# A change to a kernel

A Trainium2 kernel in Tile for eight cores. Each change is traced through the code before it is run; then its result is given, and at the end why.

## The reference

~~~python
import math
import jax, jax.numpy as jnp
from jax import lax
import numpy as np
D_MODEL = 1024
BATCH = 1
SEQ = 256
DEPTH = 1
DEC_BATCH = 1
DEC_SEQ = 2048
PAST_LEN = 128
EPS = 1e-6
POOL_WINDOWS = (2, 4, 8, 16)
POOL_GROUPS = len(POOL_WINDOWS)
POOL_WIDTH = D_MODEL
POOL_GDIM = POOL_WIDTH // POOL_GROUPS
FOUR_GROUPS = 4
FOUR_WIDTH = D_MODEL // 2
FOUR_GDIM = FOUR_WIDTH // FOUR_GROUPS
ATTN_HEADS = 4
ATTN_WIDTH = D_MODEL // 2
HEAD_DIM = ATTN_WIDTH // ATTN_HEADS
N_MEM = 256
N_BRANCH = 3
IN_SPLITS = (POOL_WIDTH, POOL_WIDTH, FOUR_WIDTH, FOUR_WIDTH, ATTN_WIDTH, ATTN_WIDTH, N_BRANCH * D_MODEL)
IN_WIDTH = sum(IN_SPLITS)
kernel_name = "gated_pool_fourier_memxattn_encoder"
def rmsnorm(x, g):
    xf = x.astype(jnp.float32)
    r = lax.rsqrt(jnp.mean(xf * xf, axis=-1, keepdims=True) + EPS)
    return (xf * r * g.astype(jnp.float32)).astype(x.dtype)
def split_cols(z):
    offs = np.cumsum(IN_SPLITS)[:-1]
    return jnp.split(z, offs, axis=-1)
def pool_mixer(u, w_grp, scale):
    B, S, _ = u.shape
    ug = u.reshape(B, S, POOL_GROUPS, POOL_GDIM).astype(jnp.float32)
    cs = jnp.concatenate([jnp.zeros((B, 1, POOL_GROUPS, POOL_GDIM), jnp.float32), jnp.cumsum(ug, axis=1)], axis=1)
    t = np.arange(S)
    outs = []
    for g, w in enumerate(POOL_WINDOWS):
        half = w // 2
        lo = np.clip(t - half, 0, S)
        hi = np.clip(t + half, 0, S)
        cnt = jnp.asarray((hi - lo).astype(np.float32))[None, :, None]
        csg = cs[:, :, g]
        win_sum = jnp.take(csg, jnp.asarray(hi), axis=1) - jnp.take(csg, jnp.asarray(lo), axis=1)
        outs.append(win_sum / cnt - ug[:, :, g])
    p = jnp.stack(outs, axis=2).astype(u.dtype)
    y = jnp.einsum('bsgc,gcd->bsgd', p, w_grp).reshape(B, S, POOL_WIDTH)
    return y * scale
def fourier_mixer(u, w_grp):
    B, S, _ = u.shape
    uh = u.reshape(B, S, FOUR_GROUPS, FOUR_GDIM).astype(jnp.float32)
    f = jnp.fft.fftn(uh, axes=(1, 3), norm='ortho').real.astype(u.dtype)
    return jnp.einsum('bsgc,gcd->bsgd', f, w_grp).reshape(B, S, FOUR_WIDTH)
def memory_xattn(q, mem_n, w_kv):
    B, S, _ = q.shape
    kv = mem_n @ w_kv
    k, v = jnp.split(kv, 2, axis=-1)
    qh = q.reshape(B, S, ATTN_HEADS, HEAD_DIM)
    kh = k.reshape(B, N_MEM, ATTN_HEADS, HEAD_DIM)
    vh = v.reshape(B, N_MEM, ATTN_HEADS, HEAD_DIM)
    s = jnp.einsum('bshd,bmhd->bhsm', qh, kh).astype(jnp.float32) * (1.0 / math.sqrt(HEAD_DIM))
    p = jax.nn.softmax(s, axis=-1).astype(vh.dtype)
    o = jnp.einsum('bhsm,bmhd->bshd', p, vh)
    return o.reshape(B, S, ATTN_WIDTH)
def trunk(x, mem, norm_in, norm_mem, w_in, w_pool_grp, pool_scale, w_four_grp, w_kv,
          w_pool_out, w_four_out, w_attn_out, b_gate, w_o, norm_f):
    for l in range(DEPTH):
        xn = rmsnorm(x, norm_in[l])
        mn = rmsnorm(mem, norm_mem[l])
        pv, pg, fv, fg, q, ag, mg = split_cols(xn @ w_in[l])
        ya = (pool_mixer(pv, w_pool_grp[l], pool_scale[l]) * jax.nn.silu(pg)) @ w_pool_out[l]
        yb = (fourier_mixer(fv, w_four_grp[l]) * jax.nn.silu(fg)) @ w_four_out[l]
        yc = (memory_xattn(q, mn, w_kv[l]) * jax.nn.silu(ag)) @ w_attn_out[l]
        ga, gb, gc = jnp.split(jax.nn.sigmoid(mg + b_gate[l]), N_BRANCH, axis=-1)
        merged = ga * ya + gb * yb + gc * yc
        x = x + merged @ w_o[l]
    return rmsnorm(x, norm_f)
def setup_float32(seed: int = 0) -> dict:
    key = jax.random.key(0)
    ks = jax.random.split(key, 20)
    f32 = jnp.float32
    nrm = lambda k, shp, s: jax.random.normal(k, shp, f32) * s
    return {
        'x_prompt': nrm(ks[0], (BATCH, SEQ, D_MODEL), 1.0),
        'x_sample': nrm(ks[1], (DEC_BATCH, DEC_SEQ, D_MODEL), 1.0),
        'mem_prompt': nrm(ks[2], (BATCH, N_MEM, D_MODEL), 1.0),
        'mem_sample': nrm(ks[3], (DEC_BATCH, N_MEM, D_MODEL), 1.0),
        'norm_in': 1.0 + nrm(ks[4], (DEPTH, D_MODEL), 0.05),
        'norm_mem': 1.0 + nrm(ks[5], (DEPTH, D_MODEL), 0.05),
        'w_in': nrm(ks[6], (DEPTH, D_MODEL, IN_WIDTH), D_MODEL ** -0.5),
        'w_pool_grp': nrm(ks[7], (DEPTH, POOL_GROUPS, POOL_GDIM, POOL_GDIM), POOL_GDIM ** -0.5),
        'pool_scale': 1.0 + nrm(ks[8], (DEPTH, POOL_WIDTH), 0.05),
        'w_four_grp': nrm(ks[9], (DEPTH, FOUR_GROUPS, FOUR_GDIM, FOUR_GDIM), FOUR_GDIM ** -0.5),
        'w_kv': nrm(ks[10], (DEPTH, D_MODEL, 2 * ATTN_WIDTH), D_MODEL ** -0.5),
        'w_pool_out': nrm(ks[11], (DEPTH, POOL_WIDTH, D_MODEL), POOL_WIDTH ** -0.5),
        'w_four_out': nrm(ks[12], (DEPTH, FOUR_WIDTH, D_MODEL), FOUR_WIDTH ** -0.5),
        'w_attn_out': nrm(ks[13], (DEPTH, ATTN_WIDTH, D_MODEL), ATTN_WIDTH ** -0.5),
        'b_gate': nrm(ks[14], (DEPTH, N_BRANCH * D_MODEL), 0.1),
        'w_o': nrm(ks[15], (DEPTH, D_MODEL, D_MODEL), D_MODEL ** -0.5),
        'norm_f': 1.0 + nrm(ks[16], (D_MODEL,), 0.05),
    }
def reference_float32(x_prompt, x_sample, mem_prompt, mem_sample, norm_in, norm_mem, w_in, w_pool_grp,
              pool_scale, w_four_grp, w_kv, w_pool_out, w_four_out, w_attn_out, b_gate, w_o, norm_f):
    y_prompt = trunk(x_prompt, mem_prompt, norm_in, norm_mem, w_in, w_pool_grp, pool_scale, w_four_grp,
                     w_kv, w_pool_out, w_four_out, w_attn_out, b_gate, w_o, norm_f)
    y_sample = trunk(x_sample, mem_sample, norm_in, norm_mem, w_in, w_pool_grp, pool_scale, w_four_grp,
                     w_kv, w_pool_out, w_four_out, w_attn_out, b_gate, w_o, norm_f)
    return (y_prompt, y_sample)
_drawn_inputs = setup_float32
def setup_float32(seed=0):
    import zlib
    import numpy as np
    out = dict(_drawn_inputs(seed))
    spreads = {}
    factors = {'norm_mem': 8.0, 'pool_scale': 4.466, 'b_gate': 4.364}
    for name, (base, spread) in spreads.items():
        noise = np.random.default_rng([zlib.crc32(name.encode()), seed]).standard_normal(out[name].shape)
        drawn = base * np.exp(spread * noise) if base else spread * noise
        out[name] = __import__('jax').numpy.asarray(drawn.astype(out[name].dtype))
    for name, factor in factors.items():
        out[name] = (out[name] * factor).astype(out[name].dtype)
    return out
def setup_inputs():
    return {k: jnp.asarray(v).astype(jnp.bfloat16) for k, v in setup_float32(0).items()}
def reference(**inputs):
    out = reference_float32(**{k: v.astype(jnp.float32) for k, v in inputs.items()})
    return jax.tree.map(lambda v: v.astype(jnp.bfloat16), out)
~~~

## The kernel

This version passes the check below.

~~~python
from contextlib import ExitStack
import numpy as np
import ml_dtypes
import concourse.bass as bass
from concourse import mybir
from concourse.expressions import smax, smin
from concourse.libnrt import PhysicalAddress, logical_to_physical_core_id
from concourse.replica_groups import get_dma_mask_from_physical
BF = mybir.dt.bfloat16
F32 = mybir.dt.float32
ALU = mybir.AluOpType
ACT = mybir.ActivationFunctionType
AX = mybir.AxisListType
GROUPS = [list(range(8))]
NP_BF = ml_dtypes.bfloat16
EPS = 1e-6
WIN = (2, 4, 8, 16)
CA, CP, CB = 0, 128, 160
NT = 288
def input_shard_spec():
    s = ("core_a", "core_b", "hbm")
    return {"mem_prompt": (None, s, None), "mem_sample": (None, s, None)}
def _selection_tables():
    out = np.zeros((8, 113, 81), np.float32)
    for r in range(8):
        row = {}
        for o, base in ((0, max(128 * r - 8, 0)), (32, min(1912 - 128 * r, 1904))):
            for s in range(2):
                for q in range(16):
                    row.setdefault(base + 128 * s + q, o + 16 * s + q)
        a, b = 128 * r, 1920 - 128 * r
        for c, t in enumerate([*range(a - 8, a), *range(a + 128, a + 136), *range(b - 8, b), *range(b + 128, b + 136)]):
            if 0 <= t < 2048:
                out[r, row[t], c] = 1
        base = min(max(32 * r - 8, 0), 208)
        for c in range(48):
            t = 32 * r - 8 + c
            if 0 <= t < 256:
                out[r, 64 + t - base, 32 + c] = 1
        out[r, 112 if r == 0 else row[b + 128], 80] = 1
    return out.astype(NP_BF)
def _pair_table():
    p = np.arange(128)
    return np.concatenate([(p[:, None] % n == p[None, :] % n).astype(np.float32) for n in (64, 32)], axis=1)
def _dft_tables():
    S = 2048
    sc = 0.5 / np.sqrt(S * 128.0)
    t = np.arange(1024)
    out = np.zeros((8, 128, 8, 2, 130), np.float32)
    alt = np.zeros((8, 1, 130), np.float32)
    for r in range(8):
        s = 128 * r + np.arange(129)
        ang = 2 * np.pi * ((t[:, None] * s[None, :]) % S) / S
        c, n = np.cos(ang) * sc, np.sin(ang) * sc
        c[0] = (s % 2 == 0) * sc
        n[0] = 0
        out[r, :, :, 0, :129] = c.reshape(8, 128, 129).transpose(1, 0, 2)
        out[r, :, :, 1, :129] = n.reshape(8, 128, 129).transpose(1, 0, 2)
        alt[r, 0, :129] = (s % 2 == 1) * sc
    SP = 256
    scp = 0.5 / np.sqrt(SP * 128.0)
    tp = np.zeros((8, 128, 2, 64), np.float32)
    R, q = np.meshgrid(np.arange(8), np.arange(16), indexing="ij")
    for r in range(8):
        s = 32 * r + np.arange(32)
        for i in range(2):
            tok = (32 * R + 16 * i + q).reshape(-1)
            ang = 2 * np.pi * ((tok[:, None] * s[None, :]) % SP) / SP
            tp[r, :, i, :32] = np.cos(ang) * scp
            tp[r, :, i, 32:] = np.sin(ang) * scp
    return out.astype(NP_BF), alt.astype(NP_BF), tp.astype(NP_BF)
def _channel_table():
    k = np.arange(128)
    ang = 2 * np.pi * ((k[:, None] * k[None, :]) % 128) / 128
    return np.concatenate([np.cos(ang), np.sin(ang)], axis=1).astype(NP_BF)
def _count_table():
    out = np.zeros((8, 4, NT), np.float32)
    for r in range(8):
        toks = [(CA, 128 * r + np.arange(128), 2048), (CP, 32 * r + np.arange(32), 256),
                (CB, 1920 - 128 * r + np.arange(128), 2048)]
        for g, w in enumerate(WIN):
            for c0, t, S in toks:
                cnt = np.clip(t + w // 2, 0, S) - np.clip(t - w // 2, 0, S)
                out[r, g, c0:c0 + len(t)] = 1.0 / cnt
    return out
def kernel(tc, ins, outs):
    nc = tc.nc
    PEe, DV, AC, PO, SY = nc.tensor, nc.vector, nc.scalar, nc.gpsimd, nc.sync
    ORDERED = {mybir.EngineType.PE, mybir.EngineType.Activation, mybir.EngineType.DVE}
    selt = nc.inline_tensor(_selection_tables(), name="c_sel")
    dft, alt, dftp = _dft_tables()
    dftt = nc.inline_tensor(dft, name="c_dft")
    altt = nc.inline_tensor(alt, name="c_alt")
    dftpt = nc.inline_tensor(dftp, name="c_dftp")
    chant = nc.inline_tensor(_channel_table(), name="c_chan")
    cntt = nc.inline_tensor(_count_table(), name="c_cnt")
    identt = nc.inline_tensor(np.eye(128, dtype=np.float32).astype(NP_BF), name="c_ident")
    pairt = nc.inline_tensor(_pair_table(), name="c_pair")
    xs_in, xp_in = ins["x_sample"], ins["x_prompt"]
    w_in = ins["w_in"]
    with ExitStack() as es:
        cst = es.enter_context(tc.sbuf_pool(name="cst", bufs=1))
        wr = es.enter_context(tc.sbuf_pool(name="wr", bufs=8))
        act = es.enter_context(tc.sbuf_pool(name="act", bufs=1))
        tmp = es.enter_context(tc.sbuf_pool(name="tmp", bufs=3))
        early_stack = ExitStack()
        ear = early_stack.enter_context(tc.sbuf_pool(name="early", bufs=1))
        psp = es.enter_context(tc.psum_pool(name="ps", bufs=8))
        def ps(dt=F32):
            return psp.tile([128, 512 if dt == F32 else 1024], dt, tag="ps", name="ps")
        def wslot():
            return wr.tile([128, 8, 512], BF, tag="w", name="w")
        def wtile(src, nk=8, after=None):
            t = wslot()
            v = t[:] if nk == 8 else t[:].rearrange("p k n -> p (k n)").rearrange("p (k n) -> p k n", k=nk)
            d = SY.dma_start(out=v, in_=src.rearrange("(k p) n -> p k n", p=128))
            if after is not None:
                tc.add_manual_dep(d.ins, after.ins.name, mybir.DependencyInfo(mybir.DependencyClass.Sync, mybir.DependencyReason.DATA),
                                  reason="load behind the exchange")
            return v
        def win(c, after=None):
            return wtile(w_in[0, :, c * 512:(c + 1) * 512], after=after)
        xA = ear.tile([128, 1024], BF, name="xA")
        xB = ear.tile([128, 1024], BF, name="xB")
        xH = ear.tile([113, 1024], BF, name="xH")
        xP = ear.tile([32, 1024], BF, name="xP")
        mem = ear.tile([64, 1024], BF, name="mem")
        sel = ear.tile([113, 81], BF, name="sel")
        ident = cst.tile([128, 128], BF, name="ident")
        vrow = ear.tile([48, 128], BF, name="vrow")
        epst = cst.tile([128, 1], F32, name="epst")
        warm = ear.tile([128, 512], BF, name="warm")
        sq0 = cst.tile([128, 1], F32, name="sq0")
        DV.memset(epst[:], EPS)
        DV.memset(warm[:], 0.0)
        eps4 = cst.tile([128, 1], F32, name="eps4")
        DV.memset(eps4[:], 4 * EPS)
        w_pg0 = wslot()
        v_pg0 = w_in[0, :, 1024:1536].rearrange("(k p) n -> p k n", p=128)
        pid = SY.partition_id()
        AC.dma_start(out=w_pg0[:, 0:2, :], in_=v_pg0[:, 0:2, :])
        apid = AC.partition_id()
        AC.dma_start(out=xP[:], in_=xp_in[0, bass.ds(apid * 32, 32), :])
        SY.dma_start(out=xA[:], in_=xs_in[0, bass.ds(pid * 128, 128), :])
        SY.dma_start(out=xB[:], in_=xs_in[0, bass.ds(1920 - pid * 128, 128), :])
        PO.dma_start(out=vrow[0:8, :], in_=ins["norm_in"][0, :].rearrange("(k p) -> k p", p=128))
        PO.dma_start(out=ident[:], in_=identt[:, :])
        AC.activation(sq0[:], epst[:], ACT.Sqrt)
        for k in (2, 5):
            SY.dma_start(out=w_pg0[:, k:k + 3, :], in_=v_pg0[:, k:k + 3, :])
        SY.dma_start(out=xH[64:112, :], in_=xp_in[0, bass.ds(smin(smax(pid * 32 - 8, 0), 208), 48), :])
        ab = smax(pid * 128 - 8, 0)
        bb = smin(1912 - pid * 128, 1904)
        for s in range(2):
            SY.dma_start(out=xH[16 * s:16 * s + 16, :], in_=xs_in[0, bass.ds(ab + 128 * s, 16), :])
            SY.dma_start(out=xH[32 + 16 * s:48 + 16 * s, :], in_=xs_in[0, bass.ds(bb + 128 * s, 16), :])
        PO.dma_start(out=xH[112:113, :], in_=xs_in[0, 1024:1025, :])
        SY.dma_start(out=sel[:], in_=selt[bass.ds(pid, 1), :, :].rearrange("o p c -> (o p) c"))
        for nm, a, b in (("norm_mem", 8, 16), ("pool_scale", 16, 24), ("b_gate", 24, 48)):
            PO.dma_start(out=vrow[a:b, :], in_=ins[nm][0, :].rearrange("(k p) -> k p", p=128))
        SY.dma_start(out=mem[0:32, :], in_=ins["mem_prompt"][0, :, :])
        SY.dma_start(out=mem[32:64, :], in_=ins["mem_sample"][0, :, :])
        w_pg = [w_pg0, win(3)]
        w_q = win(6)
        w_ag = win(7)
        w_pv = [win(0), win(1)]
        cnt = ear.tile([128, 4, NT], F32, name="cnt")
        SY.dma_start(out=cnt[:], in_=cntt[bass.ds(pid, 1), :, :].rearrange("o g t -> (o g t)").partition_broadcast(128))
        w_k = wtile(ins["w_kv"][0, :, 0:512])
        w_v = wtile(ins["w_kv"][0, :, 512:1024])
        w_fv = win(4)
        w_fg = win(5)
        wg = ear.tile([128, 4, 2, 256], BF, name="wg")
        SY.dma_start(out=wg[:], in_=ins["w_pool_grp"][0].rearrange("g (i p) d -> p g i d", p=128))
        wfg = ear.tile([128, 4, 128], BF, name="wfg")
        SY.dma_start(out=wfg[:], in_=ins["w_four_grp"][0].rearrange("g p d -> p g d"))
        chan = ear.tile([128, 256], BF, name="chan")
        SY.dma_start(out=chan[:], in_=chant[:, :])
        DT = ear.tile([128, 8, 2, 130], BF, name="DT")
        SY.dma_start(out=DT[:], in_=dftt[bass.ds(pid, 1)].rearrange("o p r k s -> (o p) r k s"))
        AT = ear.tile([1, 130], BF, name="AT")
        SY.dma_start(out=AT[:], in_=altt[bass.ds(pid, 1)].rearrange("o p s -> (o p) s"))
        TP = ear.tile([128, 2, 64], BF, name="TP")
        SY.dma_start(out=TP[:], in_=dftpt[bass.ds(pid, 1)].rearrange("o p i s -> (o p) i s"))
        startup = tc.manual_schedule(engines=ORDERED)
        startup.__enter__()
        wps, vps = ps(), ps()
        for i in range(14):
            if i == 12:
                PEe.matmul(vps[:, 0:8], lhsT=vrow[0:8, :], rhs=ident[0:8, 0:8], start=True, stop=True)
            PEe.matmul(wps[:], lhsT=warm[:, 0:128], rhs=warm[:], start=True, stop=True)
        def square_sums(src, T, nm, n=512):
            qa, r = (ear.tile([T, 1], F32, name=f"q{i}{nm}") for i in range(2))
            ja = tmp.tile([128, 1024], BF, tag="ja", name="ja", bufs=3)
            if n:
                AC.activation(ja[0:T, 0:n], src[:, 0:n], ACT.Square, scale=1.0 / 32, accum_out=qa[:])
            if n == 1024:
                return qa, None, r
            qb = ear.tile([T, 1], F32, name=f"q2{nm}")
            DV.scalar_tensor_tensor(ja[0:T, n:1024], src[:, n:1024], 1.0 / 1024, src[:, n:1024], op0=ALU.mult, op1=ALU.mult,
                                    accum_out=qb[:])
            if n == 0:
                return qb, None, r
            DV.tensor_scalar(qb[:], qb[:], EPS, None, op0=ALU.add)
            return qa, qb, r
        def root(q, T):
            AC.activation(q[2][:], q[0][:], ACT.Sqrt, bias=(epst[0:T, :] if q[1] is None else q[1][:]))
        def scale_rows(src, q):
            DV.reciprocal(q[2][:], q[2][:])
            DV.tensor_scalar(src[:], src[:], q[2][:], None, op0=ALU.mult)
        vec = cst.tile([128, 8], F32, name="vec")
        xt = act.tile([128, 8, NT], BF, name="xt")
        xh = ear.tile([128, 8, 82], BF, name="xh")
        xs = ear.tile([128, 8, 336], BF, name="xs")
        def transposes(src, d, n):
            ts = []
            for h in range(2):
                t = ps()
                for kk in range(4):
                    k = 4 * h + kk
                    PEe.matmul(t[:, kk * n:(kk + 1) * n], lhsT=src[:, k * 128:(k + 1) * 128], rhs=d, start=True, stop=True)
                ts.append(t[:, 0:4 * n].rearrange("p (k c) -> p k c", k=4))
            return ts
        qA = square_sums(xA, 128, "A")
        qP = square_sums(xP, 32, "P", n=1024)
        qB = square_sums(xB, 128, "B", n=256)
        root(qA, 128)
        root(qP, 32)
        root(qB, 128)
        DV.reciprocal(qA[2][:], qA[2][:])
        DV.reciprocal(qP[2][:], qP[2][:])
        DV.tensor_scalar(xA[:], xA[:], qA[2][:], None, op0=ALU.mult)
        AC.activation(xP[:, 0:512], xP[:, 0:512], ACT.Copy, scale=qP[2][:])
        DV.tensor_copy(vec[:], vps[:, 0:8])
        scale_rows(xB, qB)
        DV.tensor_scalar(xP[:, 512:1024], xP[:, 512:1024], qP[2][:], None, op0=ALU.mult)
        tk = [ps() for _ in range(8)]
        for src, n, c0 in ((xA, 128, CA), (xB, 128, CB), (xP, 32, CP)):
            for k in range(8):
                PEe.matmul(tk[k][:, c0:c0 + n], lhsT=src[:, k * 128:(k + 1) * 128], rhs=ident[0:n, 0:n], start=True, stop=True)
        for k in range(8):
            if k % 2 == 0:
                AC.activation(xt[:, k, :], tk[k][:, 0:NT], ACT.Copy, scale=vec[:, k:k + 1])
            else:
                DV.tensor_scalar(xt[:, k, :], tk[k][:, 0:NT], vec[:, k:k + 1], None, op0=ALU.mult)
        qH = square_sums(xH, 113, "H", n=1024)
        root(qH, 113)
        qM = square_sums(mem, 64, "M", n=1024)
        root(qM, 64)
        scale_rows(xH, qH)
        def halos():
            for h, t in enumerate(transposes(xH, sel[:], 81)):
                DV.tensor_tensor(xh[:, 4 * h:4 * h + 4, 0:81], t, vec[:, 4 * h:4 * h + 4].unsqueeze(2).to_broadcast([128, 4, 81]), op=ALU.mult)
        fp = ear.tile([128, 2, 8, 128], BF, name="fp")
        def fold(i, op):
            DV.tensor_tensor(fp[:, i, :, 1:128], xt[:, :, CA + 1:CA + 128], xt[:, :, CB + 127:CB:-1], op=op)
            DV.tensor_tensor(fp[:, i, :, 0:1], xt[:, :, CA:CA + 1], xh[:, :, 80:81], op=op)
        def segment(s, c0):
            DV.tensor_copy(xs[:, :, 144 * s + 8:144 * s + 136], xt[:, :, c0:c0 + 128])
            DV.tensor_copy(xs[:, :, 144 * s:144 * s + 8], xh[:, :, 16 * s:16 * s + 8])
            DV.tensor_copy(xs[:, :, 144 * s + 136:144 * s + 144], xh[:, :, 16 * s + 8:16 * s + 16])
        fills = [None, None, halos, lambda: scale_rows(mem, qM), lambda: DV.tensor_copy(xs[:, :, 288:336], xh[:, :, 32:80]),
                 lambda: segment(0, CA), lambda: segment(1, CB), lambda: fold(0, ALU.add), None, lambda: fold(1, ALU.subtract)]
        def proj(w, m):
            t = ps()
            for k in range(8):
                PEe.matmul(t[:, 0:NT], lhsT=w[:, k, m * 128:(m + 1) * 128], rhs=xt[:, k, :], start=k == 0, stop=k == 7)
            return t
        def silu2(dst, t):
            th = tmp.tile([128, NT], F32, tag="th", name="th")
            AC.activation(th[:], t[:, 0:NT], ACT.Tanh, scale=0.5)
            DV.scalar_tensor_tensor(dst, th[:], 1.0, t[:, 0:NT], op0=ALU.add, op1=ALU.mult)
        spg = act.tile([128, 8, NT], BF, name="spg")
        for c in range(8):
            silu2(spg[:, c, :], proj(w_pg[c // 4], c % 4))
            if fills[c]:
                fills[c]()
        qT = act.tile([128, 4, NT], BF, name="qT")
        for h in range(4):
            AC.mul(qT[:, h, :], proj(w_q, h)[:, 0:NT], float(128 ** -0.5))
        sag = act.tile([128, 4, NT], BF, name="sag")
        for h in range(4):
            silu2(sag[:, h, :], proj(w_ag, h))
            if h == 0:
                fills[9]()
        startup.__exit__(None, None, None)
        Us = ear.tile([128, 2, 512], BF, name="Us")
        Up = ear.tile([32, 512], BF, name="Up")
        pp = act.tile([128, 8, NT], BF, name="pp")
        vecm = cst.tile([128, 48], F32, name="vecm")
        mnT = ear.tile([128, 8, 64], BF, name="mnT")
        Ks = ear.tile([128, 256], BF, name="Ks")
        Vs = ear.tile([64, 512], BF, name="Vs")
        def fourier_u():
            for i in range(2):
                t = ps()
                for k in range(8):
                    PEe.matmul(t[:], lhsT=fp[:, i, k, :], rhs=w_fv[:, k, :], start=k == 0, stop=k == 7)
                last = AC.copy(Us[:, i, :], t[:])
            return last
        def fourier_up():
            t = ps()
            for k in range(8):
                for h in range(4):
                    PEe.matmul(t[h * 32:(h + 1) * 32, 0:128], lhsT=xt[:, k, CP:CP + 32], rhs=w_fv[:, k, h * 128:(h + 1) * 128],
                               start=k == 0, stop=k == 7, tile_position=(0, h * 32))
            for h in range(4):
                AC.copy(Up[:, h * 128:(h + 1) * 128], t[h * 32:(h + 1) * 32, 0:128])
        def pool(g):
            hw = WIN[g] // 2
            o, W = 8 - hw, 336 - 17 + 2 * hw
            u = tmp.tile([128, 2, 336], BF, tag="pu", name="pu", bufs=2)
            for i in range(2):
                c = 2 * g + i
                t = ps()
                for k in range(8):
                    PEe.matmul(t[:, 0:W], lhsT=w_pv[c // 4][:, k, (c % 4) * 128:(c % 4 + 1) * 128], rhs=xs[:, k, o:o + W], start=k == 0, stop=k == 7)
                AC.copy(u[:, i, 0:W], t[:, 0:W])
            a, L, st = u, W, 1
            for lv in range(g + 1):
                b = tmp.tile([128, 2, 336], BF, tag=f"pa{lv % 2}", name="pa", bufs=2)
                L -= st
                DV.tensor_tensor(b[:, :, 0:L], a[:, :, 0:L], a[:, :, st:st + L], op=ALU.add)
                a, st = b, st * 2
            d = tmp.tile([128, 2, NT], BF, tag="pd", name="pd", bufs=2)
            for c0, s0, n in ((CA, 8, 128), (CB, 152, 128), (CP, 296, 32)):
                DV.tensor_tensor(d[:, :, c0:c0 + n], a[:, :, s0 - 8:s0 - 8 + n],
                                 cnt[:, g, c0:c0 + n].unsqueeze(1).to_broadcast([128, 2, n]), op=ALU.mult)
                (DV if g == 3 else PO).tensor_tensor(pp[:, 2 * g:2 * g + 2, c0:c0 + n], d[:, :, c0:c0 + n], u[:, :, s0 - o:s0 - o + n], op=ALU.subtract)
        def mem_rows():
            vps2 = ps()
            PEe.matmul(vps2[:, 0:48], lhsT=vrow[:], rhs=ident[0:48, 0:48], start=True, stop=True)
            DV.tensor_copy(vecm[:, 8:16], vps2[:, 8:16])
            DV.tensor_scalar(vecm[:, 16:48], vps2[:, 16:48], 0.5, None, op0=ALU.mult)
            t = ps()
            for k in range(8):
                PEe.matmul(t[:, k * 64:(k + 1) * 64], lhsT=mem[:, k * 128:(k + 1) * 128], rhs=ident[0:64, 0:64], start=True, stop=True)
            DV.tensor_tensor(mnT[:], t[:].rearrange("p (k m) -> p k m", k=8),
                             vecm[:, 8:16].unsqueeze(2).to_broadcast([128, 8, 64]), op=ALU.mult)
        def kv():
            t = ps()
            for h in range(4):
                for k in range(8):
                    PEe.matmul(t[:, h * 64:(h + 1) * 64], lhsT=w_k[:, k, h * 128:(h + 1) * 128], rhs=mnT[:, k, :], start=k == 0, stop=k == 7)
            AC.copy(Ks[:], t[:, 0:256])
            t = ps()
            for k in range(8):
                for h in range(2):
                    PEe.matmul(t[h * 64:(h + 1) * 64, 0:256], lhsT=mnT[:, k, :], rhs=w_v[:, k, h * 256:(h + 1) * 256],
                               start=k == 0, stop=k == 7, tile_position=(0, h * 64))
            for h in range(2):
                last = AC.mul(Vs[:, h * 256:(h + 1) * 256], t[h * 64:(h + 1) * 64, 0:256], 0.5)
            return last
        Uall = ear.tile([128, 8, 1024], BF, name="Uall")
        Upall = ear.tile([128, 2, 512], BF, name="Upall")
        Kall = ear.tile([128, 8, 256], BF, name="Kall")
        Vall = ear.tile([128, 4, 512], BF, name="Vall")
        with tc.collective(replica_groups=GROUPS, shared_outs=[Uall[:], Upall[:], Kall[:], Vall[:]], sems=4) as cc:
            mem_rows()
            for g in range(4):
                pool(g)
            w_mg = [win(8, after=kv())]
            i2 = cc.remote_dma_broadcast_einops(Kall[:], Ks[:], remote_sem=cc.sems[2], repeat="R p c -> S p R c")
            i3 = cc.remote_dma_broadcast_einops(Vall[:], Vs[:], remote_sem=cc.sems[3], repeat="R (i p) c -> S (R p) i c", sizes={"i": 4})
            us = fourier_u()
            fourier_up()
            i0 = cc.remote_dma_broadcast_einops(Uall[:], Us[:].rearrange("p i c -> p (i c)"), remote_sem=cc.sems[0], repeat="R p c -> S p R c")
            i1 = cc.remote_dma_broadcast_einops(Upall[:], Up[:], remote_sem=cc.sems[1], repeat="R (i p) c -> S (R p) i c", sizes={"i": 2})
            w_mg += [win(9 + i, after=us) for i in range(5)]
            cc.wait_inc(cc.sems[2], i2, acquire=[Kall[:]])
            cc.wait_inc(cc.sems[3], i3, acquire=[Vall[:]])
            cc.wait_inc(cc.sems[0], i0, acquire=[Uall[:]])
            cc.wait_inc(cc.sems[1], i1, acquire=[Upall[:]])
        sfg = act.tile([128, 4, NT], BF, name="sfg")
        za, zb, zc = spg, sfg, sag
        CW = act.tile([128, 3, 4, 128], BF, name="CW")
        G = act.tile([128, 8, 3, NT], BF, name="G")
        def job_za(c):
            g, d2 = c // 2, c % 2
            t = ps()
            for i in range(2):
                PEe.matmul(t[:, 0:NT], lhsT=wg[:, g, i, d2 * 128:(d2 + 1) * 128], rhs=pp[:, 2 * g + i, :], start=i == 0, stop=i == 1)
            DV.scalar_tensor_tensor(za[:, c, :], t[:, 0:NT], vecm[:, 16 + c:17 + c], spg[:, c, :], op0=ALU.mult, op1=ALU.mult)
        Kv = Kall[:].rearrange("p r (h m) -> p r h m", h=4)
        blocks = ((CA, 128, 2), (CB, 128, 2), (CP, 32, 0))
        PN, PT = {}, {}
        def job_s(n):
            bi, hp = n // 2, n % 2
            c0, T, i0 = blocks[bi]
            t = ps()
            for hh in range(2):
                PEe.matmul(t[0:T, hh * 256:(hh + 1) * 256], lhsT=qT[:, hp * 2 + hh, c0:c0 + T],
                           rhs=Kv[:, :, hp * 2 + hh, i0 * 16:i0 * 16 + 32].rearrange("p r (i m) -> p i r m", i=2), start=True, stop=True)
            nm = tmp.tile([128, 2], F32, tag="nm", name="nm")
            DV.tensor_reduce(nm[0:T, :], t[0:T, :].rearrange("p (h m) -> p h m", h=2), axis=AX.X, op=ALU.max, negate=True)
            pe = tmp.tile([128, 2, 256], BF, tag="pe", name="pe")
            rs = tmp.tile([128, 2], F32, tag="rs", name="rs")
            for hh in range(2):
                AC.activation(pe[0:T, hh, :], t[0:T, hh * 256:(hh + 1) * 256], ACT.Exp, bias=nm[0:T, hh:hh + 1],
                              accum_out=rs[0:T, hh:hh + 1])
            DV.reciprocal(rs[0:T, :], rs[0:T, :])
            for hh in range(2):
                DV.tensor_scalar(pe[0:T, hh, :], pe[0:T, hh, :], rs[0:T, hh:hh + 1], None, op0=ALU.mult)
            PN[n] = pe
        def job_t(n):
            bi, hp = n // 2, n % 2
            T = blocks[bi][1]
            tt = ps(BF)
            for a in range(4):
                PEe.transpose(tt[:, a * T:(a + 1) * T], PN[n][0:T, a // 2, (a % 2) * 128:(a % 2 + 1) * 128], ident[0:T, 0:T])
            pt = act.tile([128, 4, T], BF, name=f"pt{n}")
            AC.copy(pt[:], tt[:, 0:4 * T].rearrange("p (a t) -> p a t", a=4))
            PT[bi, hp] = pt
        def job_pv(h):
            t = ps()
            for bi, (c0, T, i0) in enumerate(blocks):
                for i in range(2):
                    PEe.matmul(t[:, c0:c0 + T], lhsT=Vall[:, i0 + i, h * 128:(h + 1) * 128], rhs=PT[bi, h // 2][:, (h % 2) * 2 + i, :],
                               start=i == 0, stop=i == 1)
            DV.tensor_tensor(zc[:, h, :], t[:, 0:NT], sag[:, h, :], op=ALU.mult)
        def job_cw():
            for i in range(2):
                t = ps()
                for g in range(4):
                    PEe.matmul(t[:, g * 128:(g + 1) * 128], lhsT=chan[:, i * 128:(i + 1) * 128], rhs=wfg[:, g, :], start=True, stop=True)
                tv = t[:].rearrange("p (g d) -> p g d", g=4)
                AC.copy(CW[:, i, :, :], tv)
                if i == 1:
                    AC.mul(CW[:, 2, :, :], tv, -1.0)
        Uv = Uall[:].rearrange("p r (i c) -> p r i c", i=2)
        PQ = {}
        def job_d(g):
            gs = slice(g * 128, (g + 1) * 128)
            t = ps()
            for i in range(2):
                for R in range(8):
                    PEe.matmul(t[:, i * 130:i * 130 + 129], lhsT=Uv[:, R, i, gs], rhs=DT[:, R, i, 0:129], start=R == 0, stop=R == 7 and i == 1)
                if i == 0:
                    PEe.matmul(t[:, 0:129], lhsT=Uv[0:1, 0, 1, gs], rhs=AT[0:1, 0:129], start=False, stop=True)
            for i in range(2):
                PEe.matmul(t[:, 260:324], lhsT=Upall[:, i, gs], rhs=TP[:, i, :], start=i == 0, stop=i == 1)
            pq = tmp.tile([128, 324], BF, tag="pq", name="pq", bufs=2)
            AC.copy(pq[:, 0:129], t[:, 0:129])
            AC.copy(pq[:, 130:259], t[:, 130:259])
            AC.copy(pq[:, 260:324], t[:, 260:324])
            PQ[g] = pq
        def job_ch(g):
            pq, y = PQ[g], ps()
            for c0, n, w, a, b in ((CA, 128, 2, slice(0, 128), slice(130, 258)), (CP, 32, 2, slice(260, 292), slice(292, 324)),
                                   (CB, 128, 1, slice(128, 0, -1), slice(258, 130, -1))):
                PEe.matmul(y[:, c0:c0 + n], lhsT=CW[:, 0, g, :], rhs=pq[:, a], start=True, stop=False)
                PEe.matmul(y[:, c0:c0 + n], lhsT=CW[:, w, g, :], rhs=pq[:, b], start=False, stop=True)
            DV.tensor_tensor(zb[:, g, :], y[:, 0:NT], sfg[:, g, :], op=ALU.mult)
        def main_g(i):
            br, j = i // 8, i % 8
            t = proj(w_mg[br * 2 + j // 4], j % 4)
            AC.activation(G[:, j, br, :], t[:, 0:NT], ACT.Tanh, scale=0.5, bias=vecm[:, 24 + i:25 + i])
        mains = [lambda h=h: silu2(sfg[:, h, :], proj(w_fg, h)) for h in range(4)]
        mains += [lambda i=i: main_g(i) for i in range(24)]
        Z, S_, T_, V_, D_, C_ = ([(f, i) for i in range(n)] for f, n in
                                 ((job_za, 8), (job_s, 6), (job_t, 6), (job_pv, 4), (job_d, 4), (job_ch, 4)))
        jobs = [(lambda _: job_cw(), 0), Z[0], Z[1], S_[0], S_[1], S_[2], T_[0], S_[3], T_[1], S_[4], T_[2], S_[5], T_[3],
                D_[0], T_[4], D_[1], T_[5], C_[0], V_[0], D_[2], C_[1], V_[1], D_[3], C_[2], V_[2], Z[2], C_[3], V_[3],
                Z[3], Z[4], Z[5], Z[6], Z[7]]
        jobs = [jobs[0:2]] + [[x] for x in jobs[2:21]] + [jobs[21 + 2 * i:23 + 2 * i] for i in range(6)]
        for n, m in enumerate(mains):
            m()
            for f, i in jobs[n] if n < len(jobs) else ():
                f(i)
        tc.keep_in_program_order(AC.activation(sq0[:], epst[:], ACT.Sqrt))
        early_stack.close()
        lat = es.enter_context(tc.sbuf_pool(name="late", bufs=1, reuse_waits="tile"))
        w_po = [wtile(ins["w_pool_out"][0, :, h * 512:(h + 1) * 512]) for h in range(2)]
        w_fo = wtile(ins["w_four_out"][0], nk=4)
        w_ao = wtile(ins["w_attn_out"][0], nk=4)
        w_o = [wtile(ins["w_o"][0, :, h * 512:(h + 1) * 512]) for h in range(2)]
        units = {"A0": (CA, 64, 2, 0), "A1": (CA + 64, 64, 2, 64), "P": (CP, 32, 4, 0), "B0": (CB, 64, 2, 1920),
                 "B1": (CB + 64, 32, 4, 1984), "B2": (CB + 96, 32, 4, 2016)}
        rows = {nm: pid * 32 if nm == "P" else u[3] + pid * (-128 if nm[0] == "B" else 128) for nm, u in units.items()}
        xr, land = {}, {}
        nf = lat.tile([128, 512], BF, name="nf")
        nfp = lat.tile([128, 256], BF, name="nfp")
        id2 = lat.tile([128, 128], BF, name="id2")
        DV.tensor_scalar(id2[:], ident[:], 2.0, None, op0=ALU.mult)
        pair = lat.tile([128, 256], F32, name="pair")
        SY.dma_start(out=pair[:], in_=pairt[:, :])
        for h in range(2):
            SY.dma_start(out=nf[h * 64:(h + 1) * 64, :], in_=ins["norm_f"][h * 512:(h + 1) * 512].partition_broadcast(64))
        for h in range(4):
            SY.dma_start(out=nfp[h * 32:(h + 1) * 32, :], in_=ins["norm_f"][h * 256:(h + 1) * 256].partition_broadcast(32))
        for nm, (c0, T, nh, u0) in units.items():
            W = 1024 // nh
            src = (xp_in if nm == "P" else xs_in)[0, bass.ds(rows[nm], T), :]
            xr[nm] = lat.tile([128, W], BF, name="xr" + nm)
            for h in range(nh):
                SY.dma_start(out=xr[nm][h * T:(h + 1) * T, :], in_=src[:, h * W:(h + 1) * W])
        mT = lat.tile([128, 8, NT], BF, name="mT")
        for i, nms in enumerate((("A0", "A1"), ("B0", "P", "B1"), ("B2",))):
            lt, p0 = lat.tile([128, 8, 1024], BF, name=f"land{i}"), 0
            for nm in nms:
                land[nm] = lt[p0:p0 + units[nm][1], :, :]
                p0 += units[nm][1]
        out_p, out_s = outs[0], outs[1]
        is0 = pid == 0
        def outproj(c0, T, js, add=DV):
            jn = 2 if T == 64 else 1
            for j in js:
                t = ps()
                for jj in range(jn):
                    jc = j + jj
                    o = jj * 3 * T
                    ja = slice((jc % 4) * 128, (jc % 4 + 1) * 128)
                    jf = slice(jc * 128, (jc + 1) * 128)
                    for k in range(8):
                        PEe.matmul(t[:, o:o + T], lhsT=w_po[jc // 4][:, k, ja], rhs=za[:, k, c0:c0 + T], start=k == 0, stop=k == 7)
                    for k in range(4):
                        PEe.matmul(t[:, o + T:o + 2 * T], lhsT=w_fo[:, k, jf], rhs=zb[:, k, c0:c0 + T], start=k == 0, stop=k == 3)
                    for k in range(4):
                        PEe.matmul(t[:, o + 2 * T:o + 3 * T], lhsT=w_ao[:, k, jf], rhs=zc[:, k, c0:c0 + T], start=k == 0, stop=k == 3)
                t3 = tmp.tile([128, 480], BF, tag="t3", name="t3")
                t3v = t3[:, 0:jn * 3 * T].rearrange("p (j b t) -> p j b t", j=jn, b=3)
                DV.scalar_tensor_tensor(t3v, G[:, j:j + jn, :, c0:c0 + T], 1.0,
                                        t[:, 0:jn * 3 * T].rearrange("p (j b t) -> p j b t", j=jn, b=3), op0=ALU.add, op1=ALU.mult)
                s = tmp.tile([128, 160], BF, tag="s3", name="s3")
                sv = s[:, 0:jn * T].rearrange("p (j t) -> p j t", j=jn)
                add.tensor_tensor(sv, t3v[:, :, 0, :], t3v[:, :, 1, :], op=ALU.add)
                add.tensor_tensor(mT[:, j:j + jn, c0:c0 + T], sv, t3v[:, :, 2, :], op=ALU.add)
        def final_mm(nms):
            ts = {nm: ps() for nm in nms}
            for nm in nms:
                if nm[0] != "B":
                    continue
                W = 1024 // units[nm][2]
                PEe.matmul(ts[nm][:, 0:W], lhsT=id2[:], rhs=xr[nm][:], start=True, stop=False)
            for ks, ns in ((range(6), nms), *((range(6, 8), [nm]) for nm in nms)):
                for nm in ns:
                    c0, T, nh, _ = units[nm]
                    W = 1024 // nh
                    for k in ks:
                        for h in range(nh):
                            a = h * W
                            PEe.matmul(ts[nm][h * T:(h + 1) * T, 0:W], lhsT=mT[:, k, c0:c0 + T], rhs=w_o[a // 512][:, k, a % 512:a % 512 + W],
                                       start=k == 0 and nm not in "B0B1B2", stop=k == 7, tile_position=(0, h * T))
            for nm in nms:
                W = 1024 // units[nm][2]
                jk = tmp.tile([128, 1024], BF, tag="ja", name="ja", bufs=3)
                qq = lat.tile([128, 1], F32, name="qq" + nm)
                y = ts[nm]
                if nm[0] != "B":
                    y = lat.tile([128, 512], F32, tag="y", name="y", bufs=3)
                    DV.scalar_tensor_tensor(y[:, 0:W], xr[nm][:], 2.0, ts[nm][:, 0:W], op0=ALU.mult, op1=ALU.add)
                AC.activation(jk[:, 0:W], y[:, 0:W], ACT.Square, scale=1.0 / 64, accum_out=qq[:])
                Y[nm] = y, qq
        Y = {}
        def final_norm(nm):
            nh = units[nm][2]
            y, qq = Y[nm]
            t2 = ps()
            PEe.matmul(t2[:, 0:1], lhsT=pair[:, 0:128] if nh == 2 else pair[:, 128:256], rhs=qq[:], start=True, stop=True)
            r = lat.tile([128, 1], F32, name="rf" + nm)
            AC.activation(r[:], t2[:, 0:1], ACT.Sqrt, bias=eps4[:], scale=4.0)
            DV.reciprocal(r[:], r[:])
            o = lat.tile([128, 1024 // nh], BF, name="o" + nm)
            DV.scalar_tensor_tensor(o[:], y[:, 0:1024 // nh], r[:], (nf if nh == 2 else nfp)[:], op0=ALU.mult, op1=ALU.mult)
            return o
        def slot(nm, r):
            return 7 - r if nm[0] == "B" else r
        OWN = ("B1", "B2")
        def deliver(cc, sent, landed):
            for arm in tc.SwitchCoreId([mybir.EngineType.Pool], n=128):
                rank = arm.logical % 8
                first = arm.logical - rank
                root = PhysicalAddress.from_phys(logical_to_physical_core_id(first, arm.node_id_4), node_id=arm.node_id_4)
                if rank:
                    mask = get_dma_mask_from_physical(arm.pa.phys, root.phys)
                    for sem, nm, o in sent:
                        c0, T, nh, u0 = units[nm]
                        W = 1024 // nh
                        pieces = [([o[h * T:(h + 1) * T, :]],
                                   [bass.Dst(land[nm][:, slot(nm, rank), h * W:(h + 1) * W], rid=root.rid, pnc=root.pnc, write_sem=sem.sem)])
                                  for h in range(nh)]
                        cc.remote_dma_fused([bass.RemoteDMATransfer(dma_engine_mask=mask, pieces=pieces)])
                else:
                    if sent:
                        cc.wait_entry_barrier(synchronizes=[land[nm] for _, nm, _ in sent])
                    n = sum(bin(get_dma_mask_from_physical(logical_to_physical_core_id(first + q, arm.node_id_4), root.phys)).count("1")
                            for q in range(1, 8))
                    for sem, nm, o in landed:
                        cc.wait_inc(sem, n, acquire=[land[nm]])
            for sem, nm, o in landed:
                c0, T, nh, u0 = units[nm]
                if nm == "P":
                    d = out_p[0].rearrange("(r p) c -> p r c", p=32)
                else:
                    d = out_s[0, 1024 * (u0 // 1024):1024 * (u0 // 1024) + 1024, :].rearrange("(r p) c -> p r c", p=128)[u0 % 128:u0 % 128 + T]
                W = 1024 // nh
                if nm in OWN:
                    SY.dma_start(out=d, in_=land[nm], cond=is0)
                else:
                    for h in range(nh):
                        SY.dma_start(out=d[:, slot(nm, 0), h * W:(h + 1) * W], in_=o[h * T:(h + 1) * T, :], cond=is0)
                    peers = slice(0, 7) if nm[0] == "B" else slice(1, 8)
                    SY.dma_start(out=d[:, peers, :], in_=land[nm][:, peers, :], cond=is0)
        with tc.collective(replica_groups=GROUPS, shared_outs=[land[nm] for nm in units], sems=6) as cc:
            sem = dict(zip(units, cc.sems))
            def out_(nm):
                return sem[nm], nm, final_norm(nm)
            with tc.manual_schedule(engines=ORDERED):
                outproj(CA, 160, range(8))
                outproj(CB, 64, (0,))
                final_mm(["A0"])
                final_mm(["A1"])
                final_mm(["P"])
                sA0 = out_("A0")
                deliver(cc, [sA0], [sA0])
                outproj(CB, 64, (2,))
                sA1 = out_("A1")
                deliver(cc, [sA1], [sA1])
                sP = out_("P")
                deliver(cc, [sP], [sP])
                outproj(CB, 64, (4, 6))
                outproj(CB + 64, 64, (0,))
                final_mm(["B0"])
                outproj(CB + 64, 64, (2,))
                sB0 = out_("B0")
                outproj(CB + 64, 64, (4,))
                deliver(cc, [sB0], [sB0])
                outproj(CB + 64, 64, (6,))
                final_mm(["B1", "B2"])
                sB1, sB2 = out_("B1"), out_("B2")
                for (_, nm, o), copy in ((sB1, AC.copy), (sB2, DV.tensor_copy)):
                    for h in range(4):
                        copy(land[nm][:, slot(nm, 0), h * 256:(h + 1) * 256], o[h * 32:(h + 1) * 32, :])
                deliver(cc, [sB1, sB2], [sB1])
                deliver(cc, [], [sB2])
~~~

## The check

Each version is built for the chip and then run in the instruction-level simulator with its race detector on. The run must end, and the outputs must be finite and agree with the reference within bounds. A version can fail by a data race, a semaphore race, a deadlock, NaN or inf, wrong values, a read of memory that it has not written, or a refusal by the build. The simulator fills memory that was never written with NaN and refuses most reads of bytes that still belong to an earlier tile. Tile gives a tile its slot at its first write; tiles of one tag take their slots in the order in which the code first writes them, while other ready work may be reordered; a deadlock over slots is found when the kernel is built.

## Change 1, to the kernel above

~~~diff
--- before.py
+++ after.py
@@ -223,21 +223,22 @@
             return ts
         qA = square_sums(xA, 128, "A")
         qP = square_sums(xP, 32, "P", n=1024)
-        qB = square_sums(xB, 128, "B", n=256)
         root(qA, 128)
         root(qP, 32)
+        qB = square_sums(xB, 128, "B", n=256)
         root(qB, 128)
         DV.reciprocal(qA[2][:], qA[2][:])
         DV.reciprocal(qP[2][:], qP[2][:])
         DV.tensor_scalar(xA[:], xA[:], qA[2][:], None, op0=ALU.mult)
         AC.activation(xP[:, 0:512], xP[:, 0:512], ACT.Copy, scale=qP[2][:])
         DV.tensor_copy(vec[:], vps[:, 0:8])
+        DV.tensor_scalar(xP[:, 512:1024], xP[:, 512:1024], qP[2][:], None, op0=ALU.mult)
         scale_rows(xB, qB)
-        DV.tensor_scalar(xP[:, 512:1024], xP[:, 512:1024], qP[2][:], None, op0=ALU.mult)
         tk = [ps() for _ in range(8)]
-        for src, n, c0 in ((xA, 128, CA), (xB, 128, CB), (xP, 32, CP)):
+        for part in (((xA, 128, CA),), ((xP, 32, CP), (xB, 128, CB))):
             for k in range(8):
-                PEe.matmul(tk[k][:, c0:c0 + n], lhsT=src[:, k * 128:(k + 1) * 128], rhs=ident[0:n, 0:n], start=True, stop=True)
+                for src, n, c0 in part:
+                    PEe.matmul(tk[k][:, c0:c0 + n], lhsT=src[:, k * 128:(k + 1) * 128], rhs=ident[0:n, 0:n], start=True, stop=True)
         for k in range(8):
             if k % 2 == 0:
                 AC.activation(xt[:, k, :], tk[k][:, 0:NT], ACT.Copy, scale=vec[:, k:k + 1])
@@ -384,38 +385,43 @@
         Kv = Kall[:].rearrange("p r (h m) -> p r h m", h=4)
         blocks = ((CA, 128, 2), (CB, 128, 2), (CP, 32, 0))
         PN, PT = {}, {}
+        def softmax(t, nh):
+            nm = tmp.tile([128, 2], F32, tag="nm", name="nm")
+            DV.tensor_reduce(nm[:, 0:nh], t[:, 0:nh * 256].rearrange("p (h m) -> p h m", h=nh), axis=AX.X, op=ALU.max, negate=True)
+            pe = tmp.tile([128, 2, 256], BF, tag="pe", name="pe")
+            rs = tmp.tile([128, 2], F32, tag="rs", name="rs")
+            for hh in range(nh):
+                AC.activation(pe[:, hh, :], t[:, hh * 256:(hh + 1) * 256], ACT.Exp, bias=nm[:, hh:hh + 1], accum_out=rs[:, hh:hh + 1])
+            DV.reciprocal(rs[:, 0:nh], rs[:, 0:nh])
+            for hh in range(nh):
+                DV.tensor_scalar(pe[:, hh, :], pe[:, hh, :], rs[:, hh:hh + 1], None, op0=ALU.mult)
+            return pe
         def job_s(n):
             bi, hp = n // 2, n % 2
             c0, T, i0 = blocks[bi]
             t = ps()
-            for hh in range(2):
-                PEe.matmul(t[0:T, hh * 256:(hh + 1) * 256], lhsT=qT[:, hp * 2 + hh, c0:c0 + T],
-                           rhs=Kv[:, :, hp * 2 + hh, i0 * 16:i0 * 16 + 32].rearrange("p r (i m) -> p i r m", i=2), start=True, stop=True)
-            nm = tmp.tile([128, 2], F32, tag="nm", name="nm")
-            DV.tensor_reduce(nm[0:T, :], t[0:T, :].rearrange("p (h m) -> p h m", h=2), axis=AX.X, op=ALU.max, negate=True)
-            pe = tmp.tile([128, 2, 256], BF, tag="pe", name="pe")
-            rs = tmp.tile([128, 2], F32, tag="rs", name="rs")
-            for hh in range(2):
-                AC.activation(pe[0:T, hh, :], t[0:T, hh * 256:(hh + 1) * 256], ACT.Exp, bias=nm[0:T, hh:hh + 1],
-                              accum_out=rs[0:T, hh:hh + 1])
-            DV.reciprocal(rs[0:T, :], rs[0:T, :])
-            for hh in range(2):
-                DV.tensor_scalar(pe[0:T, hh, :], pe[0:T, hh, :], rs[0:T, hh:hh + 1], None, op0=ALU.mult)
-            PN[n] = pe
+            nh = 2 if T == 128 else 4
+            for hh in range(nh):
+                h = hp * 2 + hh
+                keys = Kv[:, :, h, i0 * 16:i0 * 16 + 32].rearrange("p r (i m) -> p i r m", i=2)
+                if T == 128:
+                    PEe.matmul(t[:, hh * 256:(hh + 1) * 256], lhsT=qT[:, h, c0:c0 + T], rhs=keys, start=True, stop=True)
+                else:
+                    PEe.matmul(t[h * 32:(h + 1) * 32, 0:256], lhsT=qT[:, h, c0:c0 + T], rhs=keys, start=True, stop=True, tile_position=(0, h * 32))
+            PN[n] = softmax(t, 2 if T == 128 else 1)
         def job_t(n):
-            bi, hp = n // 2, n % 2
-            T = blocks[bi][1]
+            nh = 2 if n < 4 else 1
             tt = ps(BF)
-            for a in range(4):
-                PEe.transpose(tt[:, a * T:(a + 1) * T], PN[n][0:T, a // 2, (a % 2) * 128:(a % 2 + 1) * 128], ident[0:T, 0:T])
-            pt = act.tile([128, 4, T], BF, name=f"pt{n}")
-            AC.copy(pt[:], tt[:, 0:4 * T].rearrange("p (a t) -> p a t", a=4))
-            PT[bi, hp] = pt
+            for a in range(2 * nh):
+                PEe.transpose(tt[:, a * 128:(a + 1) * 128], PN[n][:, a // 2, (a % 2) * 128:(a % 2 + 1) * 128], ident[:])
+            pt = act.tile([128, 2 * nh, 128], BF, name=f"pt{n}")
+            AC.copy(pt[:], tt[:, 0:256 * nh].rearrange("p (a t) -> p a t", a=2 * nh))
+            PT[n] = pt
         def job_pv(h):
             t = ps()
             for bi, (c0, T, i0) in enumerate(blocks):
                 for i in range(2):
-                    PEe.matmul(t[:, c0:c0 + T], lhsT=Vall[:, i0 + i, h * 128:(h + 1) * 128], rhs=PT[bi, h // 2][:, (h % 2) * 2 + i, :],
+                    PEe.matmul(t[:, c0:c0 + T], lhsT=Vall[:, i0 + i, h * 128:(h + 1) * 128], rhs=PT[2 * bi + h // 2][:, (h % 2) * 2 + i, :] if T == 128 else PT[4][:, i, h * 32:(h + 1) * 32],
                                start=i == 0, stop=i == 1)
             DV.tensor_tensor(zc[:, h, :], t[:, 0:NT], sag[:, h, :], op=ALU.mult)
         def job_cw():
@@ -458,11 +464,10 @@
         mains = [lambda h=h: silu2(sfg[:, h, :], proj(w_fg, h)) for h in range(4)]
         mains += [lambda i=i: main_g(i) for i in range(24)]
         Z, S_, T_, V_, D_, C_ = ([(f, i) for i in range(n)] for f, n in
-                                 ((job_za, 8), (job_s, 6), (job_t, 6), (job_pv, 4), (job_d, 4), (job_ch, 4)))
-        jobs = [(lambda _: job_cw(), 0), Z[0], Z[1], S_[0], S_[1], S_[2], T_[0], S_[3], T_[1], S_[4], T_[2], S_[5], T_[3],
-                D_[0], T_[4], D_[1], T_[5], C_[0], V_[0], D_[2], C_[1], V_[1], D_[3], C_[2], V_[2], Z[2], C_[3], V_[3],
-                Z[3], Z[4], Z[5], Z[6], Z[7]]
-        jobs = [jobs[0:2]] + [[x] for x in jobs[2:21]] + [jobs[21 + 2 * i:23 + 2 * i] for i in range(6)]
+                                 ((job_za, 8), (job_s, 5), (job_t, 5), (job_pv, 4), (job_d, 4), (job_ch, 4)))
+        jobs = [[(lambda _: job_cw(), 0)], [Z[0]], [Z[1]], [S_[0]], [S_[1]], [S_[2]], [T_[0]], [S_[3]], [T_[1]], [S_[4]], [T_[2]], [T_[3]],
+                [D_[0]], [T_[4]], [D_[1]], [Z[2]], [C_[0]], [V_[0]], [D_[2]], [C_[1]], [V_[1]], [D_[3], C_[2]], [V_[2]], [C_[3]], [V_[3]],
+                [Z[3]], [Z[4]], [Z[5]], [Z[6]], [Z[7]]]
         for n, m in enumerate(mains):
             m()
             for f, i in jobs[n] if n < len(jobs) else ():
@@ -525,10 +530,11 @@
                 sv = s[:, 0:jn * T].rearrange("p (j t) -> p j t", j=jn)
                 add.tensor_tensor(sv, t3v[:, :, 0, :], t3v[:, :, 1, :], op=ALU.add)
                 add.tensor_tensor(mT[:, j:j + jn, c0:c0 + T], sv, t3v[:, :, 2, :], op=ALU.add)
+        OWN = ("B1", "B2")
         def final_mm(nms):
             ts = {nm: ps() for nm in nms}
             for nm in nms:
-                if nm[0] != "B":
+                if nm not in OWN:
                     continue
                 W = 1024 // units[nm][2]
                 PEe.matmul(ts[nm][:, 0:W], lhsT=id2[:], rhs=xr[nm][:], start=True, stop=False)
@@ -540,16 +546,19 @@
                         for h in range(nh):
                             a = h * W
                             PEe.matmul(ts[nm][h * T:(h + 1) * T, 0:W], lhsT=mT[:, k, c0:c0 + T], rhs=w_o[a // 512][:, k, a % 512:a % 512 + W],
-                                       start=k == 0 and nm not in "B0B1B2", stop=k == 7, tile_position=(0, h * T))
+                                       start=k == 0 and nm not in OWN, stop=k == 7, tile_position=(0, h * T))
             for nm in nms:
                 W = 1024 // units[nm][2]
                 jk = tmp.tile([128, 1024], BF, tag="ja", name="ja", bufs=3)
                 qq = lat.tile([128, 1], F32, name="qq" + nm)
                 y = ts[nm]
-                if nm[0] != "B":
-                    y = lat.tile([128, 512], F32, tag="y", name="y", bufs=3)
+                y = lat.tile([128, 512], F32, tag="y", name="y", bufs=3)
+                if nm in OWN:
+                    AC.activation(jk[:, 0:W], ts[nm][:, 0:W], ACT.Square, scale=1.0 / 64, accum_out=qq[:])
+                    DV.tensor_tensor(y[:, 0:W], ts[nm][:, 0:W], nfp[:], op=ALU.mult)
+                else:
                     DV.scalar_tensor_tensor(y[:, 0:W], xr[nm][:], 2.0, ts[nm][:, 0:W], op0=ALU.mult, op1=ALU.add)
-                AC.activation(jk[:, 0:W], y[:, 0:W], ACT.Square, scale=1.0 / 64, accum_out=qq[:])
+                    AC.activation(jk[:, 0:W], y[:, 0:W], ACT.Square, scale=1.0 / 64, accum_out=qq[:])
                 Y[nm] = y, qq
         Y = {}
         def final_norm(nm):
@@ -561,11 +570,13 @@
             AC.activation(r[:], t2[:, 0:1], ACT.Sqrt, bias=eps4[:], scale=4.0)
             DV.reciprocal(r[:], r[:])
             o = lat.tile([128, 1024 // nh], BF, name="o" + nm)
-            DV.scalar_tensor_tensor(o[:], y[:, 0:1024 // nh], r[:], (nf if nh == 2 else nfp)[:], op0=ALU.mult, op1=ALU.mult)
+            if nm in OWN:
+                DV.tensor_scalar(o[:], y[:, 0:1024 // nh], r[:], None, op0=ALU.mult)
+            else:
+                DV.scalar_tensor_tensor(o[:], y[:, 0:1024 // nh], r[:], (nf if nh == 2 else nfp)[:], op0=ALU.mult, op1=ALU.mult)
             return o
         def slot(nm, r):
             return 7 - r if nm[0] == "B" else r
-        OWN = ("B1", "B2")
         def deliver(cc, sent, landed):
             for arm in tc.SwitchCoreId([mybir.EngineType.Pool], n=128):
                 rank = arm.logical % 8
~~~

### Trace

1. Hunks in order.
 - Startup: `qB = square_sums(...)` moves after `root(qP, 32)`. The second-half scale of xP moves before `scale_rows(xB, qB)`. The transposes into the eight `tk` banks run xA first, then xP and xB alternating per k.
 - Attention: a new `softmax(t, nh)`. `job_s` stacks four heads of the P block on four partition quadrants. `job_t` transposes all 128 partitions. PT is keyed by n, and `job_pv` indexes it anew.
 - Schedule: S_ and T_ shrink to 5 entries, and `jobs` is rewritten as a list of lists.
 - Tail: `OWN` moves up. B0 leaves the identity seed, y becomes a `lat` tile for every unit, and B1/B2 multiply by nfp before the norm factor.

2. Startup squares. `ja` has 3 buffers and its tiles come in the order A, P, B. Each is written by its own Square or `scalar_tensor_tensor`. `root(qB, 128)` reads `q[1]`, written by `DV.tensor_scalar(qb[:], qb[:], EPS, ...)` inside the moved call, still ahead of it. On DV the B sums now stand ahead of `DV.reciprocal(qA[2][:], qA[2][:])`, which needs only ACT's root of A. No cycle forms.

3. Transposes into `tk`. For k=0 the order is A columns 0:128, later P columns 128:160 and B columns 160:288. Each has start=True in the same bank. The Trainium skill's PSUM page says `first_mm` clears bits, not data, and nothing accumulates here, so A's data survives. P's 32 columns and B's 128 columns lie inside the 288 that the copies read. Both sources are fully scaled by writes above the loop (xP in halves 0:512 and 512:1024).

4. P scores. n=4 gives bi=2, hp=0, T=32, nh=4. For h=0 the output is `t[0:32, 0:256]`; for h=3 it is `t[96:128, 0:256]` at tile_position (0, 96). lhsT is `qT[:, h, 128:160]`, with 128 rows and 32 columns. Does one start=True wipe another head? Zero regions are per bank and quadrant, the four quadrants differ, and each head is one matmul; that settles it. All 128 partitions of columns 0:256 are written, so `softmax(t, 1)` reads only written data: `nm[:, 0:1]`, `pe[:, 0, :]`, `rs[:, 0:1]`.

5. Transposes of probabilities. For n=4, nh=1: a=0,1 read `PN[4][:, 0, 0:128]` and `[:, 0, 128:256]`, so pe's unwritten second half is not touched. tt columns 0:256 are written and read. pt4 is [128,2,128], and its column h*32+t is head h, token t. `PT[4][:, i, h * 32:(h + 1) * 32]` with `Vall[:, i0 + i, ...]` therefore pairs key half i correctly. For n=0..3, `PT[2 * bi + h // 2]` gives 0,1 for A and 2,3 for B, matching n=2*bi+hp. Bytes: pt4 plus pt5 were 256+256 per partition; pt4 is now 512.

6. Slots of `pe`, 3 buffers: S0, S1, S2 fill them. T0 comes before S3, T1 before S4. S4's tile is read by T4 after it. No deadlock arises.

7. Job list against its loop. `for n, m in enumerate(mains):` runs once per main, with `jobs[n] if n < len(jobs)`. mains has 4 + 24 = 28 entries, n=0..27. How many groups does the new list hold?
 - First line: CW, Z0, Z1, S0, S1, S2, T0, S3, T1, S4, T2, T3 make 12, indices 0..11.
 - Second line: D0, T4, D1, Z2, C0, V0, D2, C1, V1, [D3, C2], V2, C3, V3 make 13, indices 12..24.
 - Third line: Z3, Z4, Z5, Z6, Z7 make 5, indices 25..29.
 The total is 30. A cross-check by kind: 1+8+5+5+4+4+4 = 31 jobs, with one pair, gives 30 groups.
 The old list had 33 jobs in 1+19+6 = 26 groups, inside 28. The new one runs past the mains.

8. Trips: n=0 runs main 0 and `job_cw`; n=14 runs D1; n=25 runs Z3, n=26 Z4, n=27 Z5. Then the loop ends. Indices 28 and 29, `job_za(6)` and `job_za(7)`, are never called. No other printed line calls job_za or drains the remainder.

9. What the missing jobs leave. `za, zb, zc = spg, sfg, sag`, so za is the spg tile. `za[:, 6, :]` and `za[:, 7, :]` keep what `silu2(spg[:, c, :], ...)` wrote at c=6 and 7: (tanh+1)*t, i.e. twice the gate's silu. Those bytes are written and finite, so neither NaN nor an unwritten read results. `outproj` reads `za[:, k, c0:c0 + T]` for k in range(8), so every output row consumes them.

10. Size of the error. Channels 768..1023 are pool group 3. They should carry pool_mixer times pool_scale (drawn near 4.466) times silu; instead they carry 2*silu with no pool factor. This is a quarter of the inputs of w_pool_out, with an uncorrelated and similarly sized substitute. ya would be off by well over half of its spread. After the gate and w_o, that is a visible share of a residual stream of order 1, in all rows of both outputs. Rounding-scale bounds would not absorb this.

11. The tail. y's tag has 3 buffers: A0, A1, P, then B0 needs A0's slot, whose last reader is `final_norm("A0")`, issued earlier in `sA0 = out_("A0")`. B1 and B2 follow sA1 and sP likewise. B0 starts with `start=k == 0 and nm not in OWN`, and its residual comes from `xr[nm][:], 2.0`, so the sum is unchanged. For B1/B2, `DV.tensor_tensor(y, ts, nfp)` has one PSUM input and a [128,256] SBUF input. ACT's Square reads the same bank, and Tile serializes same-bank pairs of two engines. The square is taken before nfp, and r multiplies afterwards, so the algebra holds. `OWN` is defined before both readers, and delivery's increments and waits are unchanged.

12. Weighing. The attention stacking, startup order and tail all trace clean. The one fault is certain on every schedule: 30 groups against 28 loop trips drop Z[6] and Z[7]. Nothing blocks or becomes unwritten as a result, so the run should finish and the comparison with the reference should fail with finite, wrong outputs.

Verdict before the run: it gives wrong values (chance of passing: 3 in 100).

### Result

The version gave wrong values.

~~~text
AssertionError: relative error 2.993109e-01 > 2e-2
assert 0.2993109424166792 < 0.02
~~~

## Trying a fix

Steps 7 to 10 found this fault. The relative error 2.993109e-01 against 2e-2 fits `Z[6]` and `Z[7]` left uncalled: two eighths of `za` reach `outproj` unmixed. The repair must fit all 31 jobs into at most 28 groups; pairing the closing `job_za` entries does so.

~~~diff
--- before.py
+++ after.py
@@ -468,5 +468,5 @@
         jobs = [[(lambda _: job_cw(), 0)], [Z[0]], [Z[1]], [S_[0]], [S_[1]], [S_[2]], [T_[0]], [S_[3]], [T_[1]], [S_[4]], [T_[2]], [T_[3]],
                 [D_[0]], [T_[4]], [D_[1]], [Z[2]], [C_[0]], [V_[0]], [D_[2]], [C_[1]], [V_[1]], [D_[3], C_[2]], [V_[2]], [C_[3]], [V_[3]],
-                [Z[3]], [Z[4]], [Z[5]], [Z[6]], [Z[7]]]
+                [Z[3], Z[4]], [Z[5], Z[6]], [Z[7]]]
         for n, m in enumerate(mains):
             m()
~~~

The groups now number 12 + 13 + 3 = 28, so index 27 runs `Z[7]` on the last trip and all eight `job_za` calls precede `early_stack.close()` and `outproj`. Each pair takes one PSUM tile per job, released by its own `scalar_tensor_tensor`, and adds no SBUF tile. The order of the other jobs stays. The remaining risk is a second fault in the attention stacking or the tail that the wrong values hid; steps 4, 5 and 11 hold. Chance of passing: 93 in 100.

The patched version passed the check.

The run confirms that the patched version builds and agrees with the reference; it was not run on a chip. The patch cures the fault: all 31 jobs run in 28 groups. It gives up one job per main for two of the last three mains. "must fit all 31 jobs into at most 28 groups" is too strong: a loop over `jobs[len(mains):]` before `early_stack.close()` would also run them. The guard `if n < len(jobs)` still says nothing of an overlong list.

## Why change 1 failed

A loop over `mains` reaches only the indices that `mains` has. The guard `if n < len(jobs)` covers a job list that is too short and says nothing of one that is too long. The earlier kernel was protected by its 1 + 19 + 6 = 26 groups.

The omitted instructions are missing from the program itself, so a chip would compute the same wrong result; not run.

The trace in hindsight. The forecast was right. Steps 7 and 8 decided it, and step 9 correctly predicted finite leftovers. Step 10's size was an estimate; the reported 0.299 bears out that rounding-scale bounds do not absorb it. Its "similarly sized" is loose: with `pool_scale` near 4.466, the pool term should have roughly twice the spread of the 2*silu left in its place. In step 2 the word "now" misleads: on DV the B sums stood ahead of that reciprocal before the change too, and what moved is ACT's Square of B, which now stands behind the roots of A and P. Step 11 says "both readers" of `OWN`, but three functions read it: `final_mm`, `final_norm` and `deliver`; it is defined before all three. The arguments of steps 3 to 6 and 11 agree with the passing run: the patched version keeps the transpose order, the stacked attention and the new tail, and alters only the job list. No second fault showed.

To carry over. When a change rewrites a work list consumed by a loop over another list under a guard such as `if n < len(jobs)`, count the groups against the loop's trips and follow what in-place buffers keep for any dropped entry.
